# A change to a kernel

A Trainium2 kernel in raw Bass. Each change is traced through the code before it is run; then its result is given, and at the end why.

## The inputs

From the reference program:

~~~python
D_MODEL = 1024
BATCH = 1
SEQ = 512
DEPTH = 2
BLOCK = 128
RET_HEADS = 4
RET_DIM = 128
SB_HEADS = 8
SB_DIM = 64
DIFF_HEADS = 8
DIFF_DIM = 64
REL_BUCKETS = 32
REL_MAX_DIST = 128
D_FF = 2816
CONV_W = 3
ALPHA = (2 * DEPTH) ** 0.25
BETA = (8 * DEPTH) ** -0.25
LN_EPS = 1e-5
ROPE_BASE = 10000.0
RET_W = RET_HEADS * RET_DIM
SB_W = SB_HEADS * SB_DIM
EVEN_IN = 4 * RET_W + 3 * SB_W
EVEN_SPLITS = [RET_W, 2 * RET_W, 3 * RET_W, 4 * RET_W, 4 * RET_W + SB_W, 4 * RET_W + 2 * SB_W]
DIFF_W = DIFF_HEADS * 2 * DIFF_DIM
ODD_IN = 3 * DIFF_W
N_EVEN = (DEPTH + 1) // 2
N_ODD = DEPTH // 2
DEPTH_2 = 1
MEM_LEN = 256
EPS = 1e-6
SSD_INNER = 2 * D_MODEL
SSD_HEAD_DIM = 64
SSD_HEADS = SSD_INNER // SSD_HEAD_DIM
SSD_GROUPS = 4
SSD_HPG = SSD_HEADS // SSD_GROUPS
SSD_STATE = 128
SSD_CONV = 5
SSD_CHUNK = 128
SSD_XBC = SSD_INNER + 2 * SSD_GROUPS * SSD_STATE
ATTN_HEAD_DIM = 64
ATTN_Q_HEADS = D_MODEL // ATTN_HEAD_DIM
ATTN_KV_HEADS = 4
ATTN_WINDOW = 128
ATTN_BLOCK = 128
def setup_inputs(seed=0):
    out = dict(first_inputs(seed))
    for name, value in second_inputs(seed + 1).items():
        if name != "x":
            out[name + "_2"] = value
    return out
def setup_inputs(seed=0):
    import zlib
    import numpy as np
    out = dict(_drawn_inputs(seed))
    spreads = {}
    factors = {'lam_q1': 8.0,
     'lam_q2': 2.918,
     'lam_k2': 4.496,
     'subln_g': 8.0,
     'conv_b': 4.76,
     'norm_mix_g_2': 3.53,
     'conv_b_2': 3.3,
     'ssd_norm_g_2': 5.574,
     'attn_sink_2': 64.0,
     'norm_xattn_g_2': 8.0,
     'norm_mem_g_2': 8.0,
     'norm_ffn_g_2': 4.266,
     'norm_final_g_2': 8.058,
     'd_skip_2': 8.0}
    for name, (base, spread) in spreads.items():
        noise = np.random.default_rng([zlib.crc32(name.encode()), seed]).standard_normal(out[name].shape)
        drawn = base * np.exp(spread * noise) if base else spread * noise
        out[name] = __import__('jax').numpy.asarray(drawn.astype(out[name].dtype))
    for name, factor in factors.items():
        out[name] = (out[name] * factor).astype(out[name].dtype)
    return out
~~~

## The kernel

This version passes the check below. Parts that the changes do not touch are left out, as marked.

~~~python
import math
from contextlib import ExitStack
import numpy as np
import concourse.bass as bass
from concourse import mybir
F32 = mybir.dt.float32
F32R = mybir.dt.float32r
ALU = mybir.AluOpType
ACT = mybir.ActivationFunctionType
AX_X = mybir.AxisListType.X
ds = bass.ds
P = 128
S = 512
# ... lines 14 to 18 left out
RET_H, SB_H, DIFF_H = 4, 8, 8
# ... lines 20 to 25 left out
RING = 4
BLK = 8
DOWN = (8, 8, 6)
STAGES = [
    ("even_in", 28, (8,)), ("even_out", 8, (8,)), ("up0", 44, (8,)), ("down0", 8, DOWN),
    ("odd_in", 24, (8,)), ("odd_out", 8, (8,)), ("up1", 44, (8,)), ("down1", 8, DOWN),
# ... lines 32 to 34 left out
]
# ... lines 36 to 47 stand in the diff
for _name, _n in [
# ... lines 49 to 59 left out
for _name, _n in [("ident", 128), ("ones", 128), ("tri", 128), ("past", 128), ("notpast", 128), ("negones", 128),
                  ("upto", 128), ("onward", 128)]:
    CONST[_name] = N_CONST
    N_CONST += _n
XH, XL = 0, 8
BIG = 16
RES = 60
TMP = 68
N_SLOTS = 76
HALF = 256
# ... lines 70 to 74 left out
        first = n.start if isinstance(n, slice) else n
        for start, count, tensor in self.regions:
# ... lines 77 to 80 left out
    def at(self, first, offset, lo=0, hi=S):
        if isinstance(offset, int):
            return self[:, first + offset, lo:hi]
        start, _, tensor = next(r for r in self.regions if r[0] <= first < r[0] + r[1])
        return tensor[:, ds(offset + (first - start), 1), lo:hi].rearrange("p a n -> p (a n)")
class Units:
    def __init__(self, base, i=0, per=0):
        self.base, self.i, self.per = base, i, per
# ... lines 89 to 101 left out
        self.bank, self.in_bank = bank, n
class Places:
    def __init__(self, first, second):
        self.first, self.second = first, second
# ... lines 106 to 109 left out
        self.ps, self.b = ps, b
# ... lines 111 to 113 left out
class Tiles:
    def __init__(self, base, i=0, per=0):
        self.base, self.i, self.per = base, i, per
    def __add__(self, k):
        return Tiles(self.base + k, self.i, self.per)
    @property
    def bank(self):
        return self.base % 2
    @property
    def in_bank(self):
        return self.i * (self.per // 2) + self.base // 2
def ffn_stage_numbers(stage):
    return {"up0": 0, "down0": 0, "up1": 1, "down1": 1, "ffn_in": 2, "ffn_out": 2}[stage]
def build(nc, dram, out):
    ctx = ExitStack()
    with ctx:
        base = (nc.sbuf_base + 63) // 64 * 64
        ctx.enter_context(nc.sbuf_tensor("arena_room", [P, N_SLOTS * S + 16], F32))
        def place(name, first, n, dtype):
            return first, n, nc.alloc_sbuf_tensor_at(name, [P, n, S], dtype, offset=base + first * S * 4)
        A = Slots(place("big", BIG, RES - BIG, F32), place("res_tmp", RES, N_SLOTS - RES, F32))
        AR = Slots(place("x_split", XH, BIG, F32R), place("big_r", BIG, RES - BIG, F32R))
# ... lines 136 to 141 stand in the diff
        acc = [ctx.enter_context(nc.psum_tensor(f"acc{b}", [P, S], F32)) for b in range(2)]
        ps = ctx.enter_context(nc.psum_tensor("ps", [P, 6, S], F32))
# ... lines 144 to 154 left out
        landed = [sem(f"w_landed{i}") for i in range(RING)]
        hi_done, lo_done, units_used = sem("w_hi_done"), sem("w_lo_done"), sem("w_units_used")
        acc += [PsBank(ps, b) for b in (2, 3)]
        acc_free = [sem(f"acc_free{b}") for b in range(4)]
        s = {}
        SHARED = {
# ... lines 161 to 197 left out
            "mem_log": ("ret_log", RET_H),
# ... lines 199 to 204 stand in the diff
        }
        def ev(name):
            name = SHARED.get(name, (name, 0))[0]
            if name not in s:
                s[name] = sem(name)
            return s[name]
        def nth(name, n):
            return n + SHARED[name][1]
# ... lines 213 to 215 left out
        def repeat(eng, n, body, peel=0):
            if n - peel > 1:
                with eng.Fori(0, n - peel) as i:
                    body(i)
            else:
                for i in range(n - peel):
                    body(i)
            for i in range(n - peel, n):
                body(i)
        def load_unit(sp, u, wait=True):
# ... lines 226 to 230 left out
        def split_hi(act, u):
            if isinstance(u.count, int) and u.count >= N_UNITS:
                return
            act.wait_ge(landed[u.slot], 16 * (u.in_slot + 1))
            if u.base >= RING:
                act.wait_ge(units_used, (u + (-RING)).count + 1)
            act.activation(w_hi[:, u.slot], w_raw[:, u.slot], ACT.Copy).then_inc(hi_done, 1)
        def split_lo(dve, u):
            if isinstance(u.count, int) and u.count >= N_UNITS:
                return
            dve.wait_ge(hi_done, u.count + 1)
            dve.tensor_tensor(w_lo[:, u.slot], w_raw[:, u.slot], w_hi[:, u.slot].bitcast(F32),
                              ALU.subtract).then_inc(lo_done, 1)
        def product_tile(pe, u, t, hi, lo, blocks=(8,), n=S, ready=None):
# ... lines 245 to 261 left out
        def tile_of(stage, j, i=0):
            if stage not in HEAD:
                return Tiles(TB[stage] + j, i, 4)
            if isinstance(i, int) and 4 * i + j < 4:
                return Tiles(TB[stage] + j) if j < 2 else Spare(j, HEAD[stage])
            return Tiles(TB[stage] + j - 2, i, 4)
        def half_tile(pe, u, t, hi, lo, blocks, h, start=True, free=True, done=False, tail=False,
                      ready=None, between=()):
# ... lines 270 to 294 left out
        def tail_pe(pe, stage, hi, lo, blocks, c):
            r, per = TAIL[stage], len(blocks)
            norm = [lambda e: ln_sum_pe(e, c, 0, stage), lambda e: ln_var_pe(e, c, 0)]
            for h in range(2):
                for n in range(KD - r, KD):
                    between = norm[n - (KD - r):][:1] if per == 1 else norm
                    half_tile(pe, Units(UB[stage] + per * n), tail_tile(stage, n, h), hi, lo, blocks, h,
                              done=(h == 1), tail=True, between=between if h == 1 else ())
        def head_pe(pe, stage, hi, lo, ready, c, before):
            norm = [lambda e: ln_sum_pe(e, c, 1, before), lambda e: ln_var_pe(e, c, 1)]
            for h in range(2):
                for j in range(4):
# ... lines 307 to 312 stand in the diff
        def linear_pe(pe, stage, hi, lo, blocks=(8,), n=S, ready=None):
            tiles = dict((a, b) for a, b, _ in STAGES)[stage]
            def body(i, ready=None):
                for j in range(4):
                    product_tile(pe, Units(UB[stage] + j * len(blocks), i, 4 * len(blocks)),
                                 Tiles(TB[stage] + j, i, 4), hi, lo, blocks, n, None if j else ready)
            if ready is None:
                repeat(pe, tiles // 4, body)
            else:
                body(0, ready)
                with pe.Fori(1, tiles // 4) as i:
                    body(i)
        def tile_done(eng, u, units=1):
            eng.wait_ge(units_used, u.count + units)
# ... lines 327 to 335 stand in the diff
        def half(h):
            return slice(HALF * h, HALF * h + HALF)
        def ln_sum_pe(pe, c, h, stage):
# ... lines 339 to 342 left out
            pe.matmul(ps[:, 0, half(h)], ones, A[:, RES + KD - 1, half(h)], start=False, stop=True).then_inc(ev("ln_sum"), 1)
# ... lines 344 to 349 left out
        def ln_square_act(act, c, h):
            n = LN_HALF[c] + h
            for k in range(KD):
                act.wait_ge(ev("ln_centred"), KD * n + k + 1)
                act.activation(A[:, TMP + k, half(h)], A[:, RES + k, half(h)], ACT.Square).then_inc(ev("ln_sq"), 1)
# ... lines 355 to 414 left out
            def scale(h, at=()):
                for k in range(KD):
                    if k == 0:
                        dve.wait_ge(ev("ln_rstd"), LN_HALF[c] + h + 1)
                    ln_scale_dve(dve, c, h, g, k)
                    if k:
                        ln_lo_dve(dve, c, h, b, k - 1)
                    if k in at:
                        at[k]()
                ln_lo_dve(dve, c, h, b, KD - 1)
# ... lines 425 to 476 left out
        def input_dve(dve):
            for k in range(KD):
                dve.wait_ge(ev("x_hi"), k + 1)
                dve.tensor_tensor(AR[:, XL + k], ps[:, k % 6], AR[:, XH + k].bitcast(F32),
                                  ALU.subtract).then_inc(ev("x_lo"), 1)
# ... lines 482 to 487 left out
        def even_in_pe(pe):
            def body(i, ready=None):
                for j in range(4):
                    product_tile(pe, Units(UB["even_in"] + j, i, 4), Tiles(TB["even_in"] + j, i, 4), XH, XL,
# ... lines 492 to 499 stand in the diff
                    u, t = Units(UB["even_in"] + j, i, 4), Tiles(TB["even_in"] + j, i, 4)
                    tile_done(act, u)
                    if 4 * i + j >= 2:
                        act.wait_ge(ev("rot_done"), 4 * i + j - 1)
# ... lines 504 to 527 stand in the diff
                j = n % 2
                u, t = Units(UB["even_in"] + n), Tiles(TB["even_in"] + n)
                dve.wait_ge(ev("rot_swap"), n + 1)
                y, x = A[:, BIG + n], A[:, TMP + j]
                dve.tensor_tensor(y, acc[t.bank][:], A[:, COS], ALU.mult).then_inc(acc_free[t.bank], 1)
# ... lines 533 to 547 stand in the diff
        def packed(h):
            return ps[:, 3 * (h % 2):3 * (h % 2) + 3].rearrange("p b n -> p (b n)")
        def work(h):
            return A[:, TMP + 3 * (h % 2):TMP + 3 * (h % 2) + 3].rearrange("p b n -> p (b n)")
# ... lines 552 to 562 left out
        def ret_sb_pe(pe):
# ... lines 564 to 598 left out
                def add(c, at, lhs, x):
                    n = x.shape[-1]
                    return pe.matmul(z[:, OFF[c] + at:OFF[c] + at + n], lhs, x, start=False, stop=True,
                                     skip_group_check=True)
# ... lines 603 to 609 left out
            def values(t, chunks):
# ... lines 611 to 615 left out
                for c in chunks:
                    for h in (2 * t, 2 * t + 1):
                        mm = pe.matmul(acc[t % 2][sb_half(h), c * P:S],
                                       A[:, SV + t, c * P + 64 * (h % 2):c * P + 64 * (h % 2) + 64],
                                       sb_work(h)[:, OFF[c]:OFF[c] + LEN[c]], start=(c == 0), stop=(c == 3),
                                       skip_group_check=True)
                        if c == 3:
                            mm.then_inc(ev("sb_o"), 1)
            ret_scores(0)
            ret_scores(1)
            stage_evacuated(pe, "even_in")
            for n in range(4):
                if n >= 2:
                    pe.wait_ge(ev("ev_vtok"), nth("ev_vtok", n - 1))
                turn_values(n, acc[n % 2])
            pe.wait_ge(ev("ret_w"), CH)
# ... lines 632 to 666 left out
            def out(h):
                act.wait_ge(ev("ret_o"), h + 1)
                act.activation(ret_out(h), acc[h % 2][:], ACT.Copy).then_inc(ev("ret_o_sb"), 1)
# ... lines 670 to 953 left out
        def down_act(act, stage, c=None, b=None):
# ... lines 955 to 969 left out
            def body(i):
                for j in range(12):
                    split_hi(act, Units(UB[stage] + RING + j, i, 12))
                    if stage == "ffn_out" and j % 3 == 2:
                        n = 4 * i + j // 3
                        if n < KD - 1:
                            evacuated(act, Tiles(TB[stage] + n))
                            square(act, 3, RES, n)
# ... lines 978 to 980 left out
        def down_dve(dve, stage, c=None, g=None, b=None):
# ... lines 982 to 1010 left out
        ROW = 640
        ONEHOT, BIAS_ROW = TMP + 4, TMP + 6
        SCR_BIAS = dram["scratch_bias"]
# ... lines 1014 to 1038 left out
        def lambda_dve(dve):
            dve.wait_ge(ev("lam_exp"), 1)
            dve.tensor_tensor(small[:, 12:13], small[:, 11:12], small[:, 10:11], ALU.subtract).then_inc(ev("lam"), 1)
            dve.wait_ge(ev("lam"), 1)
            dve.tensor_scalar(NEG_LAM, small[:, 12:13], -LAM_INIT, None, ALU.add).then_inc(ev("lam"), 1)
        NEG_LAM = small[:, 13:14]
# ... lines 1045 to 1050 stand in the diff
                    u = Units(UB[stage] + first + j, i, 4)
                    t = tile_of(stage, first + j, i)
                    tile_done(act, u)
                    act.activation(A.at(base, 4 * i + (first + j)), acc[t.bank][:], ACT.Copy,
                                   scale=scale).then_inc(acc_free[t.bank], 1)
                    split_hi(act, u + RING)
            if stage in HEAD and first == 0:
                body(0)
                with act.Fori(1, n) as i:
                    body(i)
            else:
                repeat(act, n, body)
        def splits_dve(dve, stage, n):
            def body(i):
                for j in range(4):
# ... lines 1066 to 1073 stand in the diff
            c = ITEM_STAT + 8 * (it % 3) + k
# ... lines 1075 to 1089 left out
        def product_part(pe, u, t, hi, lo, ks, ready=None):
            if ks[0] == 0:
                pe.wait_ge(acc_free[t.bank], t.in_bank + 1)
# ... lines 1093 to 1480 left out
        DT, DA, ONE_ROWS, R_DIAG = 56, 57, 58, 59
# ... lines 1482 to 1485 left out
        BACK = [(S + P) * c for c in range(CH)]
        LENB = [P * (c + 1) for c in range(CH)]
        FORE = [BACK[c] + LENB[c] for c in range(CH)]
# ... lines 1489 to 1497 left out
        def part(f, b, c):
            rows, at = both(f, c)
# ... lines 1500 to 1506 left out
        def bcdt_pe(pe):
            product_tile(pe, Units(UB["bcdt"]), Tiles(TB["bcdt"]), XH, XL, ready=("h_lo", nth("h_lo", 0)))
            def body(i):
# ... lines 1510 to 1517 stand in the diff
                                      A[0:64, src, c * P:(c + 1) * P], ident[0:64, 0:64])
            mm.then_inc(ev("s_tab_t"), 1)
        def conv5_act(act, t, m, x):
            act.activation(x, acc[t.bank][:], ACT.Identity, bias=col("cb2", m),
                           scale=col("cw2", m + 48)).then_inc(ev("c5_now"), 1)
        def conv5_dve(dve, t, count, m, x):
            a = acc[t.bank]
            dve.wait_ge(ev("c5_now"), count + 1)
            for n, j in enumerate((0, 1, 3, 4)):
                d = j - 2
                o, i = (x[:, 0:S - d], a[:, d:S]) if d > 0 else (x[:, -d:S], a[:, 0:S + d])
                ins = dve.scalar_tensor_tensor(o, i, col("cw2", m + 24 * j), o, ALU.mult, ALU.add)
                if n < 3:
                    ins.then_inc(ev("c5_tap"), 1)
                    dve.wait_ge(ev("c5_tap"), 3 * count + n + 1)
                else:
                    ins.then_inc(acc_free[t.bank], 1)
        def bcdt_act(act):
            u, t = Units(UB["bcdt"]), Tiles(TB["bcdt"])
            tile_done(act, u)
            r = slice(0, 64)
            a = acc[t.bank][r]
# ... lines 1540 to 1552 stand in the diff
                    u = Units(UB["bcdt"] + 1 + j, i, 4)
                    t = Tiles(TB["bcdt"] + 1 + j, i, 4)
                    tile_done(act, u)
                    conv5_act(act, t, 4 * i + j, A.at(BT, 4 * i + j))
                    split_hi(act, u + RING)
            body(0)
            rows = rows_buf(0)
            act.wait_ge(ev("s_rows"), 8)
            for c in range(CH):
                act.activation(A[0:32, R_DIAG, c * P:(c + 1) * P], rows[0:32, FORE[c]:FORE[c] + P], ACT.Copy)
                at = BACK[c] + c * P
                ins = act.activation(A[32:64, R_DIAG, c * P:(c + 1) * P], rows[32:64, at:at + P], ACT.Copy)
            ins.then_inc(ev("s_rdiag"), 1)
            body(1)
            for n in range(2 * CH):
# ... lines 1568 to 1574 stand in the diff
                act.activation(tab[:, 1, :, g], tab_t[:, 0, :, h], ACT.Copy).then_inc(ev("s_tab1"), 1)
        def bcdt_dve(dve):
            u, t = Units(UB["bcdt"]), Tiles(TB["bcdt"])
            r = slice(0, 64)
# ... lines 1579 to 1593 stand in the diff
            def running_sums(c):
                dve.tensor_tensor_scan(rows[0:32, FORE[c]:FORE[c] + LEN[c]], A[0:32, ONE_ROWS, 0:LEN[c]],
                                       A[0:32, DA, c * P:S], 0.0, ALU.mult, ALU.add).then_inc(ev("s_rows"), 1)
# ... lines 1597 to 1603 stand in the diff
                    t = Tiles(TB["bcdt"] + 1 + j, i, 4)
                    conv5_dve(dve, t, 4 * i + j, 4 * i + j, A.at(BT, 4 * i + j))
                    split_lo(dve, u + RING)
                    if i == 0:
# ... lines 1608 to 1614 stand in the diff
                dve.tensor_tensor(tab[:, 0, :, h], tab_t[:, 1, :, h], tab[:, 1, :, g],
                                  ALU.subtract).then_inc(ev("s_tab"), 1)
        def ssd_rows_dma(pool):
            rows = rows_buf(0)
            pool.wait_ge(ev("s_rows"), 8)
            for c in range(CH):
# ... lines 1621 to 1627 stand in the diff
                    for b in range(2):
# ... lines 1629 to 1636 left out
                if 8 <= f < 8 + POOL_LO:
                    k = f - 8
                    pool.wait_ge(ev("s_vhi"), k + 1)
                    pool.tensor_tensor(AR[:, VL + k], A[:, VL + k], AR[:, VH + k].bitcast(F32),
                                       ALU.subtract).then_inc(ev("s_vlo"), 1)
# ... lines 1642 to 1646 left out
        def ssd_pe(pe):
            def heads(f, j, first=False):
# ... lines 1649 to 1655 left out
                for c in range(CH):
                    pe.wait_ge(ev("s_w"), 8 * f + (2 * c + 3))
                    for b in range(2):
                        pe.matmul(o(b, c * P, S), x(b, c), fore(f, b, c), start=(c == 0), stop=False,
                                  skip_group_check=True)
                    for b in range(2):
                        pe.matmul(o(b, 0, LENB[c]), x(b, c), back(f, b, c),
                                  start=False, stop=(c == 3), skip_group_check=True).then_inc(ev("s_pv"), 1)
# ... lines 1664 to 1670 left out
            def c_times_b(g, first):
# ... lines 1672 to 1678 stand in the diff
                    pe.matmul(ps[:, cb_bank(g, c)], A[:, BG, c * P:(c + 1) * P], A.at(CT, g), start=True,
                              stop=True).then_inc(ev("s_cbt"), 1)
            def group(g, first=False):
                for j in range(4):
# ... lines 1683 to 1693 left out
                    mm.then_inc(ev("s_xtt"), 1)
# ... lines 1695 to 1699 left out
        def ssd_act(act):
# ... lines 1701 to 1725 left out
            def group(g, first=False):
                for j in range(4):
# ... lines 1728 to 1740 left out
                    act.activation(x, x, ACT.Silu).then_inc(ev("s_xt"), 1)
                    tile_done(act, ux + 1)
                    act.activation(A[:, VH + f], acc[(tx + 1).bank][:], ACT.Silu).then_inc(acc_free[(tx + 1).bank], 1)
# ... lines 1744 to 1748 left out
                    if j == 1 and not first:
# ... lines 1750 to 1756 stand in the diff
            def exponentials(f, c):
                act.wait_ge(ev("s_cap"), 4 * f + c + 1)
                for b in range(2):
                    for k, w in ((0, fore(f, b, c)), (1, back(f, b, c))):
                        head = 2 * f + b + 32 * k
                        ins = act.activation(w, w, ACT.Exp, bias=tab[:, 0, c, head:head + 1])
                    ins.then_inc(ev("s_e"), 1)
# ... lines 1764 to 1767 left out
            squares(GROUPS - 1)
# ... lines 1769 to 1775 stand in the diff
                dve.wait_ge(ev(row_in(f, c)), 32 * (f // 2 + 1 if c < 2 else f + 1))
                rows, at = both(f, c)
                x = rows[:, :, at + c * P:at + c * P + 2 * P].rearrange("p b (k n) -> p b k n", k=2)
# ... lines 1779 to 1786 left out
            def out(f, j):
                v = A.at(VL, f)
                dve.wait_ge(ev("s_pv"), 8 * f + 4 * CH)
                dve.wait_ge(ev("s_xt"), f + 1)
                dve.scalar_tensor_tensor(v, A[:, XT + j % 2], col("dskip", f), ps[:, j % 2], ALU.mult,
                                         ALU.add).then_inc(ev("s_v0"), 1)
                dve.wait_ge(ev("s_v0"), f + 1)
                dve.tensor_tensor(v, v, A.at(VH, f), ALU.mult).then_inc(ev("s_v"), 1)
# ... lines 1795 to 2326 left out
            def body(i, ready=None):
                for j in range(4):
                    product_tile(pe, Units(UB["ffn_in"] + j, i, 4), Tiles(TB["ffn_in"] + j, i, 4), XH, XL,
                                 ready=None if j else ready)
                    if ready is not None and j == 0:
                        rms_pe(pe, 2)
# ... lines 2333 to 2336 left out
            def body(i):
                for q in range(2):
                    gate, _, _, prod = pair_work(q)
                    u, t = Units(UB["ffn_in"] + 2 * q, i, 4), Tiles(TB["ffn_in"] + 2 * q, i, 4)
                    split_hi(act, u + RING)
                    evacuated(act, t)
                    act.activation(gate, gate, ACT.Silu).then_inc(ev("silu"), 1)
                    split_hi(act, u + (1 + RING))
                    act.wait_ge(ev("prod"), 44 + 2 * i + q + 1)
                    act.activation(AR.at(GH, 2 * i + q), prod, ACT.Copy).then_inc(ev("g_hi"), 1)
# ... lines 2347 to 2392 left out
        dve_stages = [
# ... lines 2394 to 2400 stand in the diff
            bcdt_dve, ssd_dve, lambda e: gated_dve(e, "br_ssd", 0, (8, 8)),
# ... lines 2402 to 2407 left out
        def _(sp):
# ... lines 2409 to 2480 left out
    parts, at = [], 0
# ... lines 2482 to 2493 left out
def pairs(w, axis=-1):
# ... lines 2495 to 2505 left out
    at = np.cumsum([0, 2048, 2048, 1024, 64, 1024, 256, 256, 1024, 1024]).tolist()
# ... lines 2507 to 2509 left out
        gate, branch = unit_stack(gate, (8,)), unit_stack(branch, blocks)
# ... lines 2511 to 2615 left out
~~~

## The check

Each version is built for the chip and then run in the instruction-level simulator with its race detector on. The run must end, and the outputs must be finite and agree with the reference within bounds. A version can fail by a data race, a semaphore race, a deadlock, NaN or inf, wrong values, a read of memory that it has not written, or a refusal by the build. The simulator fills memory that was never written with NaN and refuses most reads of bytes that still belong to an earlier tile.

## Change 1, to the kernel above

~~~diff
--- before.py
+++ after.py
@@ -36,12 +36,14 @@
 UNITS = {"br_ssd": 24}
 TAIL = {"even_out": 4, "down0": 1, "odd_out": 4}
 HEAD = {"up0": 0, "odd_in": 1, "up1": 2}
+ST_FIRST, ST_PAIRS = 8, {"even_in": 10, "odd_in": 8}
+ST_BASE = {"even_in": 0, "odd_in": 10}
 UB, TB = {}, {}
 _u = _t = 0
 for _name, _tiles, _blocks in STAGES:
     UB[_name], TB[_name] = _u, _t
     _u += UNITS.get(_name, _tiles * len(_blocks or ()))
-    _t += _tiles + TAIL.get(_name, 0) - 2 * (_name in HEAD)
+    _t += _tiles + TAIL.get(_name, 0) - 2 * (_name in HEAD) - ST_PAIRS.get(_name, 0)
 N_UNITS = _u
 PAR = {}
 N_PAR = 0
@@ -136,6 +138,8 @@
         w_raw = ctx.enter_context(nc.sbuf_tensor("w_raw", [P, RING, BLK * P], F32))
         w_hi = ctx.enter_context(nc.sbuf_tensor("w_hi", [P, RING, BLK * P], F32R))
         w_lo = ctx.enter_context(nc.sbuf_tensor("w_lo", [P, RING, BLK * P], F32R))
+        w_sum = nc.alloc_sbuf_tensor_at("w_sum", [P, RING, BLK * P], F32,
+                                        offset=base + (N_SLOTS * S + 16 + 2 * RING * BLK * P) * 4)
         par = ctx.enter_context(nc.sbuf_tensor("par", [P, N_PAR], F32))
         const = ctx.enter_context(nc.sbuf_tensor("const", [P, N_CONST], F32))
         small = ctx.enter_context(nc.sbuf_tensor("small", [P, 128], F32))
@@ -199,6 +203,19 @@
             "mem_rstd": ("ret_rstd", RET_H),
             "mem_n": ("ret_n", RET_H),
             "mem_hi": ("sb_abs", SB_H),
+            "s_abs": ("sb_abs_first", SB_H),
+            "s_exp": ("sb_exp_first", SB_H),
+            "s_log": ("sb_log_first", SB_H),
+            "s_logdt": ("sb_log", SB_H),
+            "s_a": ("sb_a_first", SB_H),
+            "s_tab1": ("sb_exp", SB_H),
+            "s_rdiag": ("sb_abs", 2 * SB_H),
+            "s_ones": ("sb_sp", SB_H),
+            "s_da": ("ret_w", 16),
+            "s_dt": ("sb_neg", 2 * SB_H),
+            "s_tab": ("sb_softplus", 2 * SB_H),
+            "s_tab_t": ("sb_o", SB_H),
+            "s_xtt": ("sb_z", 2 * SB_H),
             "mem_lo": ("ret_y", RET_H),
             "kv_out": ("x_saved", 16),
             "kv_back": ("mem_in", 16),
@@ -307,6 +324,10 @@
                     half_tile(pe, Units(UB[stage] + j), tile_of(stage, j), hi, lo, (8,), h, start=(h == 0), free=(h == 0),
                               done=(h == 1), ready=None if j else (ready[0], ready[1] + KD * h),
                               between=norm[j:j + 1] if h == 0 else ())
+            if stage in ST_PAIRS:
+                for j in range(4, ST_FIRST):
+                    product_tile(pe, Units(UB[stage] + j), tile_of(stage, j - 4, 1), hi, lo)
+                return
             with pe.Fori(1, dict((a, b) for a, b, _ in STAGES)[stage] // 4) as i:
                 for j in range(4):
                     product_tile(pe, Units(UB[stage] + j, i, 4), tile_of(stage, j, i), hi, lo)
@@ -327,9 +348,222 @@
         def evacuated(eng, t):
             eng.wait_ge(acc_free[t.bank], t.in_bank + 2)
         def stage_evacuated(eng, stage):
-            tiles = dict((a, b) for a, b, _ in STAGES)[stage] - 2 * (stage in HEAD)
+            tiles = dict((a, b) for a, b, _ in STAGES)[stage] - 2 * (stage in HEAD) - ST_PAIRS.get(stage, 0)
             for k in (2, 1):
                 evacuated(eng, Tiles(TB[stage] + tiles - k))
+            if stage in ST_PAIRS:
+                eng.wait_ge(ev("st_add"), 3 * (ST_BASE[stage] + ST_PAIRS[stage]))
+        QW = 4 * P
+        T_HI = {"even_in": BIG + 28, "odd_in": BIG + 24}
+        T_LO = {stage: first + 8 for stage, first in T_HI.items()}
+        ST_SNAP = {"even_in": (RES + 6, RES + 7, TMP + 2), "odd_in": (TMP, TMP + 1, TMP + 2)}
+        ST_IN = ((XH, XL, 0, 0), (0, None), (1, None), (XH, XL, 4, 1), (2, None), (XH, XL, 4, 0), (3, None))
+        def st_unit(stage, p):
+            return Units(UB[stage] + ST_FIRST + 2 * p)
+        def st_tile(stage, p):
+            return Tiles(TB[stage] + ST_FIRST - 2 * (stage in HEAD) + p)
+        def st_form(w, n):
+            return w[:, n % 8 // 2, QW * (n % 2):QW * (n % 2) + QW]
+        def st_raw(stage, p, row, column):
+            return w_raw[:, (st_unit(stage, p) + row).slot, QW * column:QW * column + QW]
+        def st_landed(eng, stage, p, row):
+            u = st_unit(stage, p) + row
+            eng.wait_ge(landed[u.slot], 16 * (u.in_slot + 1))
+        def st_multiplied(eng, stage, n):
+            p, f = divmod(n, 7)
+            if f == 6:
+                tile_done(eng, st_unit(stage, p), 2)
+            else:
+                eng.wait_ge(ev("st_used"), 6 * (ST_BASE[stage] + p) + f + 1)
+        def st_place_free(eng, stage, n):
+            if n < 8:
+                tile_done(eng, Units(UB[stage] + ST_FIRST - RING + n // 2))
+            else:
+                st_multiplied(eng, stage, n - 8)
+        def st_last_form(stage, v):
+            return max(n for n in range(7 * ST_PAIRS[stage]) if n % 8 // 2 == v)
+        def st_banks(t):
+            return acc[t.bank][:, 0:HALF], ps[:, 4, 0:HALF], ps[:, 5, 0:HALF]
+        def st_snap(stage, p, n):
+            return A[:, ST_SNAP[stage][n], HALF * (p % 2):HALF * (p % 2) + HALF]
+        def st_x(stage, f, lo, k):
+            where = ST_IN[f]
+            if len(where) == 2:
+                first = (T_LO if lo else T_HI)[stage] + 2 * where[0]
+                return AR[:, first + k // 2, HALF * (k % 2):HALF * (k % 2) + HALF]
+            return AR[:, where[lo] + where[2] + k, HALF * where[3]:HALF * where[3] + HALF]
+        def strassen_pe(pe, stage):
+            for p in range(ST_PAIRS[stage]):
+                g, u, t = ST_BASE[stage] + p, st_unit(stage, p), st_tile(stage, p)
+                a, b, c = st_banks(t)
+                pe.wait_ge(acc_free[t.bank], t.in_bank + 1)
+                for f, to in enumerate((a, b, a, b, a, c, a)):
+                    if f == 6:
+                        pe.wait_ge(lo_done, u.count + 2)
+                        pe.wait_ge(ev("st_add"), 3 * g + 2)
+                    else:
+                        pe.wait_ge(ev("st_lo"), 6 * g + f + 1)
+                    if 2 <= f <= 4:
+                        pe.wait_ge(ev("st_snap"), 3 * g + f - 1)
+                    if p and f in (1, 5):
+                        pe.wait_ge(ev("st_add"), 3 * g - (2 if f == 1 else 0))
+                    if p == 0 and len(ST_IN[f]) == 2:
+                        pe.wait_ge(ev("t_lo"), 4 * (stage == "odd_in") + ST_IN[f][0] + 1)
+                    wh, wl = st_form(w_hi, 7 * p + f), st_form(w_lo, 7 * p + f)
+                    for k in range(4):
+                        cols = slice(k * P, k * P + P)
+                        for n, (w, lo) in enumerate(((wh, 0), (wh, 1), (wl, 0))):
+                            mm = pe.matmul(to, w[:, cols], st_x(stage, f, lo, k), start=(f in (0, 1, 5) and k == n == 0),
+                                           stop=(k == 3 and n == 2 and f in (3, 5, 6)), skip_group_check=True)
+                    if f == 6:
+                        mm.then_inc(units_used, 2)
+                    else:
+                        mm.then_inc(ev("st_used"), 1)
+        def st_hi(act, stage, p, f):
+            n, g = 7 * p + f, ST_BASE[stage] + p
+            st_place_free(act, stage, n)
+            if f in (0, 5, 6):
+                st_landed(act, stage, p, f // 6)
+                x = st_raw(stage, p, f // 6, f // 5)
+            else:
+                act.wait_ge(ev("st_sum"), 4 * g + f)
+                x = st_form(w_sum, n)
+            ins = act.activation(st_form(w_hi, n), x, ACT.Copy)
+            if f == 6:
+                ins.then_inc(hi_done, 2)
+            else:
+                ins.then_inc(ev("st_hi"), 1)
+        def st_sum(dve, stage, p, f):
+            n, g = 7 * p + f, ST_BASE[stage] + p
+            st_place_free(dve, stage, n)
+            if f == 1:
+                st_landed(dve, stage, p, 0)
+                st_landed(dve, stage, p, 1)
+                x, y, op = st_raw(stage, p, 1, 0), st_raw(stage, p, 1, 1), ALU.add
+            elif f == 2:
+                dve.wait_ge(ev("st_sum"), 4 * g + 1)
+                x, y, op = st_form(w_sum, n - 1), st_raw(stage, p, 0, 0), ALU.subtract
+            elif f == 3:
+                dve.wait_ge(ev("st_sum"), 4 * g + 2)
+                x, y, op = st_raw(stage, p, 0, 1), st_form(w_sum, n - 1), ALU.subtract
+            else:
+                x, y, op = st_raw(stage, p, 0, 0), st_raw(stage, p, 1, 0), ALU.subtract
+            dve.tensor_tensor(st_form(w_sum, n), x, y, op).then_inc(ev("st_sum"), 1)
+        def st_lo(dve, stage, p, f):
+            n, g = 7 * p + f, ST_BASE[stage] + p
+            if f == 6:
+                dve.wait_ge(hi_done, st_unit(stage, p).count + 2)
+            else:
+                dve.wait_ge(ev("st_hi"), 6 * g + f + 1)
+            x = st_raw(stage, p, f // 6, f // 5) if f in (0, 5, 6) else st_form(w_sum, n)
+            ins = dve.tensor_tensor(st_form(w_lo, n), x, st_form(w_hi, n).bitcast(F32), ALU.subtract)
+            if f == 6:
+                ins.then_inc(lo_done, 2)
+            else:
+                ins.then_inc(ev("st_lo"), 1)
+        def strassen_act(act, stage, out, scale=None, finish=None):
+            pairs = ST_PAIRS[stage]
+            for p in range(pairs):
+                g, u, t = ST_BASE[stage] + p, st_unit(stage, p), st_tile(stage, p)
+                a, b, c = st_banks(t)
+                by = scale(p) if scale else 1.0
+                after = 0
+                for f in range(7):
+                    if p + 1 < pairs:
+                        st_hi(act, stage, p + 1, f)
+                    if f < 3:
+                        act.wait_ge(ev("st_used"), 6 * g + f + 1)
+                        if f == 0 and p >= 2:
+                            act.wait_ge(ev("st_add"), 3 * (g - 2) + 3)
+                        act.activation(st_snap(stage, p, f), (a, b, a)[f], ACT.Copy, scale=by).then_inc(ev("st_snap"), 1)
+                    if f == 6:
+                        tile_done(act, u, 2)
+                        act.activation(out(p, 1, 0), a, ACT.Silu if finish and p in (2, 3) else ACT.Copy,
+                                       scale=by).then_inc(acc_free[t.bank], 1)
+                    while p + 1 == pairs and after < RING and st_last_form(stage, after) <= 7 * p + f:
+                        st_multiplied(act, stage, st_last_form(stage, after))
+                        split_hi(act, st_unit(stage, pairs) + after)
+                        after += 1
+                if finish:
+                    finish(p)
+        def strassen_dve(dve, stage, out, scale=None):
+            pairs = ST_PAIRS[stage]
+            for p in range(pairs):
+                g, t = ST_BASE[stage] + p, st_tile(stage, p)
+                a, b, c = st_banks(t)
+                by = scale(p) if scale else 1.0
+                after = 0
+                def add(n):
+                    dve.wait_ge(ev("st_used"), 6 * g + 4 + n)
+                    dve.wait_ge(ev("st_snap"), 3 * g + 3 - (n == 1))
+                    to, x = out(p, n == 1, n < 2), (b, a, c)[n]
+                    snap = st_snap(stage, p, (2, 1, 0)[n])
+                    if by == 1.0:
+                        ins = dve.tensor_tensor(to, x, snap, ALU.add)
+                    else:
+                        ins = dve.scalar_tensor_tensor(to, x, by, snap, ALU.mult, ALU.add)
+                    ins.then_inc(ev("st_add"), 1)
+                if p + 1 < pairs:
+                    q = p + 1
+                    st_lo(dve, stage, q, 0)
+                    st_sum(dve, stage, q, 1)
+                    st_sum(dve, stage, q, 2)
+                    st_lo(dve, stage, q, 1)
+                    st_sum(dve, stage, q, 3)
+                    st_lo(dve, stage, q, 2)
+                    st_sum(dve, stage, q, 4)
+                    add(0)
+                    st_lo(dve, stage, q, 3)
+                    add(1)
+                    st_lo(dve, stage, q, 4)
+                    st_lo(dve, stage, q, 5)
+                    add(2)
+                    st_lo(dve, stage, q, 6)
+                else:
+                    for n in range(3):
+                        add(n)
+                        split_lo(dve, st_unit(stage, pairs) + n)
+                    split_lo(dve, st_unit(stage, pairs) + 3)
+        def t_form(stage, n):
+            first = T_LO[stage] + 2 * n
+            return A[:, first:first + 2].rearrange("p s (h n) -> p (s h) n", h=2)
+        def t_input(hi, rows, tokens):
+            return AR[:, hi + 4 * rows:hi + 4 * rows + 4, HALF * tokens:HALF * tokens + HALF].bitcast(F32)
+        def t_step(dve, stage, n):
+            done = 8 * (stage == "odd_in")
+            def whole(to, rows, tokens):
+                dve.tensor_tensor(t_form(stage, to), t_input(XH, rows, tokens), t_input(XL, rows, tokens),
+                                  ALU.add).then_inc(ev("t_sum"), 1)
+            def less(to, x, y):
+                dve.wait_ge(ev("t_sum"), done + n)
+                dve.tensor_tensor(t_form(stage, to), t_form(stage, x), t_form(stage, y),
+                                  ALU.subtract).then_inc(ev("t_sum"), 1)
+            if n == 0:
+                whole(0, 0, 1)
+            elif n == 1:
+                whole(1, 1, 1)
+            elif n == 2:
+                less(2, 1, 0)
+            elif n == 3:
+                whole(3, 0, 0)
+            elif n == 4:
+                less(0, 0, 3)
+            elif n == 5:
+                less(1, 1, 0)
+            elif n == 6:
+                whole(3, 1, 0)
+            else:
+                less(3, 3, 1)
+        T_READY = (5, 6, 3, 8)
+        def t_hi(act, stage, n):
+            act.wait_ge(ev("t_sum"), 8 * (stage == "odd_in") + T_READY[n])
+            at = T_HI[stage] + 2 * n, T_LO[stage] + 2 * n
+            act.activation(AR[:, at[0]:at[0] + 2], A[:, at[1]:at[1] + 2], ACT.Copy).then_inc(ev("t_hi"), 1)
+        def t_lo(dve, stage, n):
+            dve.wait_ge(ev("t_hi"), 4 * (stage == "odd_in") + n + 1)
+            at = T_HI[stage] + 2 * n, T_LO[stage] + 2 * n
+            dve.tensor_tensor(AR[:, at[1]:at[1] + 2], A[:, at[1]:at[1] + 2], AR[:, at[0]:at[0] + 2].bitcast(F32),
+                              ALU.subtract).then_inc(ev("t_lo"), 1)
         LN_HALF = (0, 2, 4, 6)
         LN_TAIL = (4, 1, 4, 0)
         LN_SUMS = (0, 10, 17, 27)
@@ -492,8 +726,8 @@
                                  ready=None if j else ready)
             body(0, ("x_lo", 0))
             bias_pe(pe)
-            with pe.Fori(1, 7) as i:
-                body(i)
+            body(1)
+            strassen_pe(pe, "even_in")
         def even_in_act(act):
             def rotary(i):
                 for j in range(4):
@@ -504,24 +738,26 @@
                     x = A[:, TMP + j % 2]
                     act.activation(x[0:64], acc[t.bank][64:P], ACT.Copy)
                     act.activation(x[64:P], acc[t.bank][0:64], ACT.Copy).then_inc(ev("rot_swap"), 1)
-                    split_hi(act, u + RING)
+                    if i == 0:
+                        split_hi(act, u + RING)
+                        continue
+                    for f in (2 * j, 2 * j + 1)[:2 - j // 3]:
+                        st_hi(act, "even_in", 0, f)
+                    t_hi(act, "even_in", j)
             rotary(0)
             bias_act(act)
             rotary(1)
-            def rest(first, n, func, scale=1.0):
-                def body(i):
-                    for j in range(4):
-                        u = Units(UB["even_in"] + first + j, i, 4)
-                        t = Tiles(TB["even_in"] + first + j, i, 4)
-                        tile_done(act, u)
-                        act.activation(A.at(BIG, 4 * i + (first + j)), acc[t.bank][:], func,
-                                       scale=scale).then_inc(acc_free[t.bank], 1)
-                        split_hi(act, u + RING)
-                repeat(act, n, body)
-            rest(8, 1, ACT.Copy)
-            rest(12, 1, ACT.Silu)
-            rest(16, 1, ACT.Copy, 0.125)
-            rest(20, 2, ACT.Copy)
+            def gate(p):
+                if p in (2, 3):
+                    act.wait_ge(ev("st_add"), 3 * (ST_BASE["even_in"] + p) + 3)
+                    first = BIG + ST_FIRST + 2 * p
+                    for x in (A[:, first], A[:, first + 1, HALF:S]):
+                        act.activation(x, x, ACT.Silu).then_inc(ev("ret_gate"), 1)
+            strassen_act(act, "even_in", even_out_at, even_scale, gate)
+        def even_out_at(p, m, half):
+            return A[:, BIG + ST_FIRST + 2 * p + m, HALF * half:HALF * half + HALF]
+        def even_scale(p):
+            return 0.125 if p in (4, 5) else 1.0
         def even_in_dve(dve):
             dve.wait_ge(ev("tables_in"), 16)
             for n in range(8):
@@ -533,15 +769,33 @@
                 dve.tensor_tensor(x, x, A[:, SIN], ALU.mult).then_inc(ev("rot_sin"), 1)
                 dve.wait_ge(ev("rot_sin"), n + 1)
                 dve.tensor_tensor(y, y, x, ALU.add).then_inc(ev("rot_done"), 1)
-                split_lo(dve, u + RING)
+                if n < 4:
+                    split_lo(dve, u + RING)
+                    for m in (2 * n, 2 * n + 1):
+                        t_step(dve, "even_in", m)
+                if n == 4:
+                    st_lo(dve, "even_in", 0, 0)
+                    st_sum(dve, "even_in", 0, 1)
+                if n == 5:
+                    t_lo(dve, "even_in", 0)
+                    st_sum(dve, "even_in", 0, 2)
+                    st_lo(dve, "even_in", 0, 1)
+                    st_sum(dve, "even_in", 0, 3)
+                if n == 6:
+                    t_lo(dve, "even_in", 1)
+                    st_sum(dve, "even_in", 0, 4)
+                    st_lo(dve, "even_in", 0, 2)
+                    st_lo(dve, "even_in", 0, 3)
+                if n == 7:
+                    t_lo(dve, "even_in", 2)
+                    for f in (4, 5, 6):
+                        st_lo(dve, "even_in", 0, f)
+                    t_lo(dve, "even_in", 3)
                 if n == 1:
                     lambda_products_dve(dve)
                 if n == 6:
                     lambda_dve(dve)
-            def body(i):
-                for j in range(4):
-                    split_lo(dve, Units(UB["even_in"] + 8 + j + RING, i, 4))
-            repeat(dve, 5, body)
+            strassen_dve(dve, "even_in", even_out_at, even_scale)
         V_TILES = [RV, RV + 1, RV + 2, RV + 3, SV, SV + 1, SV + 2, SV + 3]
         OFF = [0, 512, 1024, 896]
         LEN = [S - c * P for c in range(CH)]
@@ -1045,6 +1299,7 @@
         DQ, DK, DV, DS, DYH, DYL, DBIAS = BIG, BIG + 8, BIG + 16, BIG + 24, BIG + 28, BIG + 36, RES
         def odd_in_pe(pe):
             head_pe(pe, "odd_in", XH, XL, ("x_lo", x_los["odd_in"]), 1, "down0")
+            strassen_pe(pe, "odd_in")
         def copy_tiles_act(act, stage, first, n, base, scale=1.0):
             def body(i):
                 for j in range(4):
@@ -1066,8 +1321,40 @@
                     split_lo(dve, Units(UB[stage] + j + RING, i, 4))
             repeat(dve, n, body)
         def odd_in_act(act):
-            copy_tiles_act(act, "odd_in", 0, 2, DQ, 0.125)
-            copy_tiles_act(act, "odd_in", 8, 4, DQ)
+            for n in range(ST_FIRST):
+                u, t = Units(UB["odd_in"] + n), tile_of("odd_in", n % 4, n // 4)
+                tile_done(act, u)
+                act.activation(A[:, DQ + n], acc[t.bank][:], ACT.Copy, scale=0.125).then_inc(acc_free[t.bank], 1)
+                if n < 4:
+                    split_hi(act, u + RING)
+                    continue
+                j = n - 4
+                for f in (2 * j, 2 * j + 1)[:2 - j // 3]:
+                    st_hi(act, "odd_in", 0, f)
+                t_hi(act, "odd_in", j)
+            strassen_act(act, "odd_in", odd_out_at)
+        def odd_out_at(p, m, half):
+            return A[:, DQ + ST_FIRST + 2 * p + m, HALF * half:HALF * half + HALF]
+        def odd_in_dve(dve):
+            for j in range(4):
+                split_lo(dve, Units(UB["odd_in"] + j + RING))
+                for m in (2 * j, 2 * j + 1):
+                    t_step(dve, "odd_in", m)
+            st_lo(dve, "odd_in", 0, 0)
+            st_sum(dve, "odd_in", 0, 1)
+            t_lo(dve, "odd_in", 0)
+            st_sum(dve, "odd_in", 0, 2)
+            st_lo(dve, "odd_in", 0, 1)
+            st_sum(dve, "odd_in", 0, 3)
+            t_lo(dve, "odd_in", 1)
+            st_sum(dve, "odd_in", 0, 4)
+            st_lo(dve, "odd_in", 0, 2)
+            st_lo(dve, "odd_in", 0, 3)
+            t_lo(dve, "odd_in", 2)
+            for f in (4, 5, 6):
+                st_lo(dve, "odd_in", 0, f)
+            t_lo(dve, "odd_in", 3)
+            strassen_dve(dve, "odd_in", odd_out_at)
         N_ITEMS = DIFF_H * CH
         ITEM_STAT = 16
         def d_stat(it, k, n=1):
@@ -1510,8 +1797,8 @@
                 for j in range(4):
                     product_tile(pe, Units(UB["bcdt"] + 1 + j, i, 4), Tiles(TB["bcdt"] + 1 + j, i, 4), XH, XL)
             repeat(pe, 2, body)
-            pe.wait_ge(ev("s_rdiag"), 1)
-            pe.wait_ge(ev("s_logdt"), 1)
+            pe.wait_ge(ev("s_rdiag"), nth("s_rdiag", 1))
+            pe.wait_ge(ev("s_logdt"), nth("s_logdt", 1))
             for k, src in enumerate((R_DIAG, DT)):
                 for c in range(CH):
                     mm = pe.transpose(ps[:, 4, 256 * k + 64 * c:256 * k + 64 * c + 64],
@@ -1540,13 +1827,13 @@
             d = A[r, DT]
             act.wait_ge(ev("x_saved"), 16)
             act.activation(d, a, ACT.Abs, bias=par[r, PAR["dtb"]:PAR["dtb"] + 1]).then_inc(ev("s_abs"), 1)
-            act.wait_ge(ev("s_abs"), 1)
+            act.wait_ge(ev("s_abs"), nth("s_abs", 1))
             act.activation(d, d, ACT.Exp, scale=-1.0).then_inc(ev("s_exp"), 1)
-            act.wait_ge(ev("s_exp"), 1)
+            act.wait_ge(ev("s_exp"), nth("s_exp", 1))
             act.activation(d, d, ACT.Ln, bias=1.0).then_inc(ev("s_log"), 1)
             act.activation(small[r, 40:41], par[r, PAR["alog"]:PAR["alog"] + 1], ACT.Exp).then_inc(ev("s_a"), 1)
             split_hi(act, u + RING)
-            act.wait_ge(ev("s_da"), 1)
+            act.wait_ge(ev("s_da"), nth("s_da", 1))
             act.activation(d, d, ACT.Ln).then_inc(ev("s_logdt"), 1)
             def body(i):
                 for j in range(4):
@@ -1568,7 +1855,7 @@
                 evacuated(act, Tiles(TB["bcdt"] + 1 + n))
                 act.activation(A[:, BT + n], A[:, BT + n], ACT.Silu).then_inc(ev("s_bc"), 1)
             table_of_exp_and_ln(act)
-            act.wait_ge(ev("s_tab_t"), 1)
+            act.wait_ge(ev("s_tab_t"), nth("s_tab_t", 1))
             tab_t = ps[:, 4].rearrange("p (k c h) -> p k c h", k=2, c=CH)
             for k in range(2):
                 h, g = slice(32 * k, 32 * k + 32), slice(32 - 32 * k, 64 - 32 * k)
@@ -1579,15 +1866,15 @@
             a, d, e = acc[t.bank][r], A[r, DT], A[r, DA]
             dve.wait_ge(ev("x_saved"), 16)
             dve.memset(A[r, ONE_ROWS], 1.0).then_inc(ev("s_ones"), 1)
-            dve.wait_ge(ev("s_log"), 1)
+            dve.wait_ge(ev("s_log"), nth("s_log", 1))
             dve.tensor_scalar(e, a, par[r, PAR["dtb"]:PAR["dtb"] + 1], 0.0, ALU.add,
                               ALU.max).then_inc(acc_free[t.bank], 1)
             evacuated(dve, t)
             dve.tensor_tensor(d, d, e, ALU.add).then_inc(ev("s_dt"), 1)
-            dve.wait_ge(ev("s_dt"), 1)
-            dve.wait_ge(ev("s_a"), 1)
+            dve.wait_ge(ev("s_dt"), nth("s_dt", 1))
+            dve.wait_ge(ev("s_a"), nth("s_a", 1))
             dve.tensor_scalar(e, d, small[r, 40:41], -1.0, ALU.mult, ALU.mult).then_inc(ev("s_dt"), 1)
-            dve.wait_ge(ev("s_dt"), 2)
+            dve.wait_ge(ev("s_dt"), nth("s_dt", 2))
             dve.tensor_scalar(d, d, 2.0 ** -64, None, ALU.max).then_inc(ev("s_da"), 1)
             split_lo(dve, u + RING)
             rows = rows_buf(0)
@@ -1597,7 +1884,7 @@
                 n = LENB[c]
                 dve.tensor_tensor_scan(rows[32:64, BACK[c]:BACK[c] + n][:, ::-1], A[32:64, ONE_ROWS, 0:n],
                                        A[32:64, DA, 0:n][:, ::-1], 0.0, ALU.mult, ALU.add).then_inc(ev("s_rows"), 1)
-            dve.wait_ge(ev("s_ones"), 1)
+            dve.wait_ge(ev("s_ones"), nth("s_ones", 1))
             def body(i):
                 for j in range(4):
                     u = Units(UB["bcdt"] + 1 + j, i, 4)
@@ -1608,7 +1895,7 @@
                         running_sums(j)
             body(0)
             body(1)
-            dve.wait_ge(ev("s_tab1"), 2)
+            dve.wait_ge(ev("s_tab1"), nth("s_tab1", 2))
             tab_t = ps[:, 4].rearrange("p (k c h) -> p k c h", k=2, c=CH)
             for k in range(2):
                 h, g = slice(32 * k, 32 * k + 32), slice(32 - 32 * k, 64 - 32 * k)
@@ -1621,7 +1908,7 @@
                 for r, at, n in ((slice(0, 32), FORE[c], LEN[c]), (slice(32, 64), BACK[c], LENB[c])):
                     pool.dma_start(SCR_ROWS[:, at:at + n], rows[r, at:at + n]).then_inc(ev("s_rows_out"), 16)
             pool.wait_ge(ev("s_rows_out"), 2 * CH * 16)
-            pool.wait_ge(ev("s_rdiag"), 1)
+            pool.wait_ge(ev("s_rdiag"), nth("s_rdiag", 1))
             for f in range(SSD_TILES):
                 for c in range(CH):
                     before = f - 1 if c < 2 else f
@@ -1672,7 +1959,7 @@
                 pe.wait_ge(ev("s_bg"), g + 1)
                 if first:
                     pe.wait_ge(ev("s_bc"), 2 * CH)
-                    pe.wait_ge(ev("s_tab"), 2)
+                    pe.wait_ge(ev("s_tab"), nth("s_tab", 2))
                 for c in range(CH):
                     if c == 3 and not first:
                         pe.wait_ge(ev("s_v0"), 4 * g - 1)
@@ -1750,7 +2037,7 @@
                         rstd(g - 1)
                     exponentials(f, 0)
                     exponentials(f, 1)
-                    act.wait_ge(ev("s_xtt"), f + 1)
+                    act.wait_ge(ev("s_xtt"), nth("s_xtt", f + 1))
                     act.activation(A[:, XTOK + j % 2], ps[:, 2], ACT.Copy).then_inc(ev("s_xtok"), 1)
                     split_hi(act, ux + 1 + RING)
                     exponentials(f, 2)
@@ -1769,7 +2056,7 @@
             rstd(GROUPS - 1)
             highs(GROUPS - 1)
         def ssd_dve(dve):
-            dve.wait_ge(ev("s_tab"), 2)
+            dve.wait_ge(ev("s_tab"), nth("s_tab", 2))
             dve.memset(small[:, 41:42], 0.0).then_inc(ev("s_pv"), 2 * CH)
             dve.memset(small[:, 42:43], 0.0).then_inc(ev("s_w"), 1)
             def cap(f, head, c):
@@ -2394,7 +2681,7 @@
             input_dve, even_in_dve, ret_sb_dve,
             lambda e: mixer_out_dve(e, "even_out", 0, "ln1_g0", "ln1_b0"),
             lambda e: conv_up_dve(e, "up0"), lambda e: down_dve(e, "down0", 1, "ln2_g0", "ln2_b0"),
-            lambda e: splits_dve(e, "odd_in", 6), diff_dve,
+            odd_in_dve, diff_dve,
             lambda e: mixer_out_dve(e, "odd_out", 2, "ln1_g1", "ln1_b1"),
             lambda e: conv_up_dve(e, "up1"), lambda e: down_dve(e, "down1", 3),
             lambda e: norms_dve(e, "ln2_g1", "mix_g"),
~~~

### Trace

1. The hunks in order.
- Constants: `ST_PAIRS`, `ST_BASE`; `TB` shrinks by 10 tiles for even_in and 8 for odd_in.
- `w_sum` is placed at a computed SBUF offset.
- SHARED: 13 `s_*` names move onto older semaphores with offsets.
- `head_pe`: odd_in runs units 4 to 7, then returns.
- `stage_evacuated` gains an `st_add` wait. The Strassen helpers are new: `ps[:, 4]`, `ps[:, 5]`, acc, snap slots, T slots, semaphores `st_*`, `t_*`.
- even_in on PE, ACT and DVE: tiles 8 to 27 become pairs; gates use `ret_gate`.
- odd_in on PE, ACT and DVE: the same.
- bcdt and ssd: waits go through `nth`. `dve_stages` takes `odd_in_dve`.

2. Tile numbers. even_in has 8 + 10 = 18 = 28 - 10 tiles. odd_in has 6 numbered + 8 = 14 = 24 - 2 - 8. Both reductions are even, so later bank parity holds. In `head_pe`, `tile_of(stage, 3, 1)` gives TB+1 at i=1, which acts as TB+5, and `st_tile` starts at TB+6. The counts agree.

3. `w_sum`. The offset is arena (76·512+16 floats) plus two rings of 4096 floats, which is where `w_lo` follows `w_raw` and `w_hi` if allocation is contiguous from an aligned base. So `w_sum` aliases `w_lo`. Does a lo form destroy a sum still needed? Sum 2 reads sum 1, and sum 3 reads sum 2. DVE order is sum1, sum2, lo1, sum3, lo2, sum4, both in the prologues and in the loop. ACT's read of sum f is covered by `dve.wait_ge(ev("st_hi"), 6 * g + f + 1)`. The in-place subtract is elementwise on equal addresses. This closes, given the contiguous placement.

4. The algebra. Sums: S1=A21+A22, S2=S1-A11, S4=A12-S2, S3=A11-A21. T forms after eight steps: 0=B12-B11, 1=B22-T1, 2=B22-B12, 3=B21-T2. Bank a collects P1, then +S2T2, +S3T3, +A22(B21-T2); b collects S1T1+S4B22; c holds A12B21. Adds: b+snap2=C12, a+snap1=C22, c+snap0=C11, and the final a=C21. These are Winograd's identities. The scale 0.125 is applied to both the snap and the added bank.

5. T readiness. `T_READY = (5, 6, 3, 8)` matches the last write of each form. `less` waits for `done + n`, which is n earlier steps. The first t_step follows rot_swap 1, hence unit 0 used, hence all of `x_lo`; in odd_in it follows `split_lo(4)`, hence unit 0 used for both halves. PE's `t_lo` wait is by form number. No unwritten T read appears.

6. The form ring. Pair 0's form n uses slot n//2, freed by unit 4+n//2. From n=8 on, form n-8 is waited for. Last forms for even_in (70 forms): slots 0, 1, 2, 3 end at 65, 67, 69, 63. ACT takes units 28 to 31 at f = 2, 4, 6, 6 of pair 9, and unit 28 maps to slot 0. For odd_in, 104+24 is also slot 0. `hi_done`, `lo_done` and `units_used` rise by 2 per pair, so later unit counts agree.

7. Deadlock, even_in start. ACT j=0 does swap 5, hi 0, then hi 1 waits for sum 1. DVE n=4 needs only swap 5, then lo 0 and sum 1. At n=5, t_lo 0 needs t_hi 0 from j=0; sums 2 and 3 feed ACT's hi 2 and 3. At n=6, sum 4 feeds hi 4. At n=7, lo 6 needs hi_done 10 = 8+2. In the steady state, the gate's `st_add` 3g+3 needs hi(q,5), issued before the gate. In the last pair, split_lo 30 needs ACT f=6, which needs PE f=6, which needs only two adds. It runs through.

8. PSUM inside the pairs. f=2, 3, 4 wait for snaps 1, 2, 3. f=6 waits for `st_add` 3g+2, so b and a have been read. Next pair: f=1 waits for 3g-2 (add 0 of the previous), f=5 waits for 3g (add 2 of the previous). Snap 1 and add 0 on b are ordered by `st_snap` 3g+3. Bank c of pair p is therefore protected by pair p+1's f=5 wait.

9. What protects bank c after the last even_in pair? g=9: PE f=6 waits for `st_add` 29, meaning adds 0 and 1. Add 2, `dve.tensor_tensor(to, c, snap, ALU.add)` on `ps[:, 5, 0:256]`, waits for `st_used` 60 and makes `st_add` 30. PE then leaves `strassen_pe` and begins the retention stage: `ret_scores(0)`, `ret_scores(1)`, and only then `stage_evacuated(pe, "even_in")`, which is where `st_add` 30 is waited for.

10. Which banks does `ret_scores(1)` use? `packed(1)` is `ps[:, 3:6]`, with offsets 0, 512, 1024, 896; chunk 2 at 1024 to 1279 is `ps[:, 5, 0:256]`, exactly bank c's columns. The body of `ret_scores` is left out. It is untouched, and before the change even_in's products used acc only, so nothing then obliged it to wait for a late DVE instruction; q and k needed `rot_done`, which ends at pair 0. If scores go into `packed(h)`, PE writes bank 5 with nothing ordering it after DVE's add 2. DVE may also be held at split_lo 29 by ACT's hi 29 before add 2. `ret_scores(0)` touches banks 0 to 2 and gives time but no order. The Trainium skill's PSUM page says two engines on one bank and quadrant are not arbitrated and must be semaphore-guarded.

11. Does odd_in have the same gap? Its next PE users are in left-out lines, so it stays undecided. Gates: `ret_gate` Silu passes run on ACT before the acc_free increments of pairs 8 and 9, so `stage_evacuated` covers them.

12. Shared semaphores. `ret_w` 16 = 4 heads × CH; `sb_o` 8 = 8 heads; `s_rdiag` starts at 16 after `mem_hi`'s 8 on `sb_abs`. The printed waits on renamed names all pass through `nth`. The other totals are in left-out lines.

13. Weighing. Algebra, rings and wait cycles close. The open access is DVE's last read of `ps[:, 5]` against `ret_scores(1)`, issued ahead of the `st_add` wait that would cover it. A left-out wait could still order it, but none is printed. The forecast is a data race on that PSUM bank.

Verdict before the run: it fails with a data race (chance of passing: 36 in 100).

### Result

The version failed with a data race.

~~~text
PsumBankConflict: PSUM bank conflict (core 0): PE WRITE(ps) and the earlier DVE READ(ps) both use PSUM bank 7, partitions 0-31, and nothing orders them: the earlier instruction is DVE instruction #202 and engine PE is only synchronized with DVE instructions through #200.
Prior Instruction I-20645 : DVE TensorTensor wait:S[st_snap]>=30 out=[dt.float32@big_49_set+13312:[[22528, 128], [1, 256]]] in=[dt.float32@ps_set+2560:[[3072, 128], [1, 256]], dt.float32@res_tmp_50_set+3328:[[8192, 128], [1, 256]]] op=AluOpType.add  update:S[st_add]++1
Current Instruction I-1931 :  PE Matmult out=[dt.float32@ps_set+2560:[[3072, 128], [1, 256]]] in=[dt.float32@big_49_set+768:[[22528, 128], [1, 256]], dt.float32@big_49_set+2816:[[22528, 128], [1, 128]]] start_tensor_calc=True stop_tensor_calc=True tile_size=(128, 128) tile_position=(0, 0) 
~~~

## Trying a fix

Steps 9 and 10 found it: PE's write at `ps_set+2560` is `ret_scores(1)`, chunk 2, and DVE #202, waiting on `st_snap` 30, is the last pair's add 2. A wait for the last `st_add` ending `strassen_pe` orders them and closes odd_in's exit too.

~~~diff
--- before.py
+++ after.py
@@ -420,4 +420,5 @@
                     else:
                         mm.then_inc(ev("st_used"), 1)
+            pe.wait_ge(ev("st_add"), 3 * (ST_BASE[stage] + ST_PAIRS[stage]))
         def st_hi(act, stage, p, f):
             n, g = 7 * p + f, ST_BASE[stage] + p
~~~

The wait asks for 30 after even_in and 54 after odd_in, exactly the totals of three adds per pair. The last add needs only `st_used` from matmuls already issued and ACT's splits of following units, none of which needs later PE work, so no cycle appears. Later increments follow the wait through `st_used`. The remaining risk is a second fault, in the renamed semaphores or in odd_in, that the first one hid. Chance of passing: 77 in 100.

The patched version passed the check.

The patched version passed, which confirms the order at even_in's exit; it was not run on a chip. The last add also waits for `st_snap`, which the case for the fix leaves out; those copies need the pair's first three products and the adds of an earlier pair, none of which needs later PE work, so there is still no cycle. The patch cures the race but adds more order than needed: `ret_scores(0)`, on banks 0 to 2, now waits too and loses its overlap with the last add. By the printed `packed`, the wait could stand between the two score calls; that placement rests on the left-out body of `ret_scores`. That odd_in's exit needed closing is a guess at left-out lines.

## Why change 1 failed

The deciding rule, from the message and from the Trainium skill's PSUM page, is that two engines' accesses to one PSUM bank and quadrant must be separated by a semaphore. In the earlier passing kernel the printed even_in product and evacuation lines used `acc`, so no late DVE read of `ps[:, 5]` existed. A run on a chip could go wrong too: that page gives `PSUM_COLLISION` and wrong read data when the two overlap.

The trace in hindsight. One detail of step 3 is false: both prologues issue `st_sum` 4 before `st_lo` 2, so only the loop has the order it gives. Its conclusion stands, because sum 4 reads only `w_raw` and lo 2 still follows sum 3. Steps 9 and 10 decided the case and hold; step 10 rested on the left-out body of `ret_scores`, and the message settles it. Step 3's condition on contiguous placement and step 12's unseen semaphore totals are settled for the simulator by the patched version. Whether odd_in's exit was open, as step 11 asks, stays undecided by the patched version, because the patch places its wait there too.

To carry over. When a stage starts using extra PSUM banks, find each engine's last access to each bank and quadrant and check that another engine's first access there in the next stage is ordered after it by a semaphore; a stage-end wait issued after early work of the next stage does not protect that work.
